# A change to a kernel

A Trainium2 kernel in Tile. Each change is traced through the code before it is run; then its result is given, and at the end why.

## The inputs

From the reference program:

~~~python
D_MODEL = 1024
BATCH = 1
SEQ = 512
DEPTH = 2
DEC_BATCH = 8
DEC_SEQ = 8
PAST_LEN = 4096
PAGE_SIZE = 128
F32 = jnp.float32
EPS = 1e-6
N_EVEN = (DEPTH + 1) // 2
N_ODD = DEPTH // 2
D_FF = 2816
GLA_H = 4
GLA_DK = D_MODEL // 16
GLA_DV = D_MODEL // 8
GLA_LOWRANK = 16
GLA_TAU = 16.0
GLA_CHUNK = 64
GLA_QK_W = GLA_H * GLA_DK
GLA_V_W = GLA_H * GLA_DV
GMLP_G = 4
GMLP_DG = D_MODEL // 8
GMLP_W = GMLP_G * GMLP_DG
GMLP_CHUNK = 128
AB_SPLITS = (GLA_QK_W, 2 * GLA_QK_W, 2 * GLA_QK_W + GLA_V_W, 2 * GLA_QK_W + 2 * GLA_V_W,
             2 * GLA_QK_W + 2 * GLA_V_W + GLA_LOWRANK, 2 * GLA_QK_W + 2 * GLA_V_W + GLA_LOWRANK + GMLP_W)
AB_IN = 2 * GLA_QK_W + 2 * GLA_V_W + GLA_LOWRANK + 2 * GMLP_W
AB_MIX = GLA_V_W + GMLP_W
ML_INNER = 2 * D_MODEL
ML_H = 4
ML_DH = ML_INNER // ML_H
ML_CONV = 4
ML_BLOCK = 4
ML_NB = ML_INNER // ML_BLOCK
ML_CHUNK = 128
kernel_name = 'hybrid_gla_gmlp_mlstm_macaron_step'
_first_inputs = setup_inputs
_narrow_inputs = setup_inputs
~~~

The reference program's inputs, by name, type and shape:

~~~text
x_prompt: float32 [1, 512, 1024]
x_sample: float32 [8, 8, 1024]
c_prompt: float32 [1, 1024]
c_sample: float32 [8, 1024]
state_gla_S: float32 [1, 8, 4, 64, 128]
state_mlstm_C: float32 [1, 8, 4, 512, 512]
state_mlstm_n: float32 [1, 8, 4, 512]
state_mlstm_m: float32 [1, 8, 4]
state_mlstm_conv: float32 [1, 8, 3, 2048]
ada_w: float32 [2, 1024, 9216]
ada_b: float32 [2, 9216]
ffn_norm: float32 [2, 2, 1024]
ffn_w_gate: float32 [2, 2, 1024, 2816]
ffn_w_up: float32 [2, 2, 1024, 2816]
ffn_w_down: float32 [2, 2, 2816, 1024]
mix_norm: float32 [2, 1024]
ab_w_in: float32 [1, 1024, 2576]
gla_w_a2: float32 [1, 16, 256]
gla_b_a: float32 [1, 256]
gla_norm: float32 [1, 128]
gmlp_norm: float32 [1, 128]
gmlp_ws: float32 [1, 4, 128, 128]
gmlp_bs: float32 [1, 4, 128]
ab_w_out: float32 [1, 1024, 1024]
ml_w_in: float32 [1, 1024, 4096]
ml_conv_w: float32 [1, 4, 2048]
ml_conv_b: float32 [1, 2048]
ml_wq: float32 [1, 512, 4, 4]
ml_wk: float32 [1, 512, 4, 4]
ml_wv: float32 [1, 512, 4, 4]
ml_w_gates: float32 [1, 6144, 8]
ml_b_gates: float32 [1, 8]
ml_norm: float32 [1, 2048]
ml_skip: float32 [1, 2048]
ml_w_out: float32 [1, 2048, 1024]
final_norm: float32 [1024]
final_ada_w: float32 [1024, 2048]
final_ada_b: float32 [2048]
~~~

## The kernel

This version passes the check below. Parts that the changes do not touch are left out, as marked.

~~~python
from contextlib import ExitStack
import numpy as np
import concourse.bass as bass
import concourse.tile as tile
from concourse import mybir
F32 = mybir.dt.float32
F32R = mybir.dt.float32r
AF = mybir.ActivationFunctionType
ALU = mybir.AluOpType
AX = mybir.AxisListType
PSUM = bass.MemoryType.PSUM
P = 128
D = 1024
KD = 8
TP = 512
NS = 8
LS = 8
TS = NS * LS
T = TP + TS
HT = T // 2
# ... lines 21 to 24 left out
MH = 4
MB = 16
# ... lines 27 to 50 left out
        yield (1024, lambda a, u=u: _lhs(a[key][0][u * 256:(u + 1) * 256, c0:c0 + 512]))
# ... lines 52 to 65 left out
def ml_units():
    yield from pair_units("ml_w_in", 0, KS)
    for f in range(2, 32):
        yield cols_unit("ml_w_in", f * P)
    for h in range(MH):
        for m in range(0, KD, 2):
            yield (KD * P, lambda a, h=h, m=m: np.concatenate([_lhs(a["ml_w_out"][0][h * 512:h * 512 + 512, c * P:c * P + P]) for c in (m, m + 1)], 1))
def all_units():
    yield from ffn_units(0, 0)
    yield from ab_units()
    yield from ffn_units(0, 1)
    yield from ffn_units(1, 0)
# ... lines 78 to 84 stand in the diff
    for name, shape in parts.items():
        n = int(np.prod(shape))
        v = t[:, c0:c0 + n]
        if len(shape) > 1:
            ax = "abcd"[:len(shape)]
            v = v.rearrange(f"p ({' '.join(ax)}) -> p {' '.join(ax)}", **dict(zip(ax, shape)))
# ... lines 91 to 93 left out
class Trunk:
    def __init__(self, ctx, tc, ins, outs):
        self.tc, self.nc, self.ins, self.outs = tc, tc.nc, ins, outs
# ... lines 97 to 100 left out
        self.psd = pool("psd", 2, space=PSUM)
# ... lines 102 to 110 left out
        self.ones = c.tile([P, P], F32, name="ones")
        self.ident = c.tile([P, P], F32, name="ident")
        self.eps = c.tile([P, 1], F32, name="eps")
        self.cs = c.tile([P, KD, 32], F32, name="cs")
        self.units, self.pieces, off = [], [], 0
        for u, (n, _) in enumerate(all_units()):
# ... lines 117 to 126 left out
        self.queue = []
# ... lines 128 to 134 left out
    def w_split(self, upto):
        nc = self.nc
        while self.n_split < min(upto, len(self.pieces)):
# ... lines 138 to 140 left out
            hi = self.wp.tile([P, 512], F32R, name="whi", tag="whi", bufs=4)
            lo = self.wp.tile([P, 512], F32R, name="wlo", tag="wlo", bufs=4)
# ... lines 143 to 155 left out
        mm = self.nc.tensor.matmul
# ... lines 157 to 160 left out
        ps = self.psd.tile([P, 2, 512], F32, name="psd", tag="psd")
# ... lines 162 to 174 left out
        for _ in self.dense_gen(xs, order, box.append):
            pass
        return box[0]
    def dense_pair(self, xs, order):
        ps = [self.psd.tile([P, 2, 512], F32, name="psd", tag="psd") for _ in range(2)]
        for j0 in range(0, len(order), 4):
            ws = [self.piece(), self.piece()]
# ... lines 182 to 232 left out
        for _ in range(n):
# ... lines 234 to 243 left out
    def log_exp(self):
        self.nc.scalar.preload_act_table_set("natural_log_exp_and_others")
    def rsqrt(self, out, in_, scale, tmp):
        self.nc.scalar.activation(tmp, in_, AF.Ln, bias=self.eps[:tmp.shape[0]], scale=scale)
        self.nc.scalar.activation(out, tmp, AF.Exp, scale=-0.5)
# ... lines 249 to 254 left out
    def ps1(self):
        return self.psc.tile([P, 512], F32, name="psc", tag="psc")
    def ss_tiles(self):
        return [self.ps1() for _ in range(2)]
    def norm(self, s, ss, hook=None, last=False, mid=None):
        with self.tc.tile_pool(name=f"norm{s}", bufs=1, reuse_waits="tile") as pool:
# ... lines 261 to 263 left out
        tt = nc.vector.tensor_tensor
# ... lines 265 to 268 left out
        nc.scalar.activation(rstd, rstd, AF.Exp, scale=-0.5)
# ... lines 270 to 308 left out
        t = self.work.tile([P, TS], F32, name="xs", tag="xs")
# ... lines 310 to 312 left out
    def ada_pool(self, ctx, name, bufs, stop):
        self.adap = ctx.enter_context(self.tc.tile_pool(name=name, bufs=bufs, reuse_waits="tile"))
        self.adas = self.adap
        self.ada_ahead, self.ada_stop = bufs - 1, stop
# ... lines 317 to 321 left out
    def ffn(self, l, i, ss, fills, gap):
# ... lines 323 to 325 left out
        self.norm(s, ss, mid=self.ffn_mid)
        with ExitStack() as ctx:
            hp = ctx.enter_context(self.tc.tile_pool(name=f"hp{l}{i}", bufs=1, reuse_waits="tile"))
            self.ada_pool(ctx, f"ada{l}{i}", 6, 8 * gap)
            xs = self.xk()
            f0 = 0
            v2 = lambda t: t.rearrange("p (a n) -> p a n", a=2)
# ... lines 333 to 375 left out
    def with_ada(self, gens, n, every):
        for j, _ in enumerate(x for g in gens for x in g):
            yield
            if n and j % every == every - 1:
                self.fill(1)
                n -= 1
                yield
    def pump(self, n):
        while n and self.queue:
            try:
                next(self.queue[0])
                n -= 1
            except StopIteration:
                self.queue.pop(0)
# ... lines 390 to 392 left out
    def drive(self, gen):
        for n in gen:
            self.pump(n or 0)
# ... lines 396 to 398 left out
        mm = self.nc.tensor.matmul
        acc = [self.psd.tile([P, 2, 512], F32, name="psd", tag="psd") for _ in range(2)]
        ps = [acc[i // 2][:, i % 2, :] for i in range(4)] + [self.ps1()[:TS]]
# ... lines 402 to 411 left out
    def mixer0(self, ss):
        nc = self.nc
        tt, act = nc.vector.tensor_tensor, nc.scalar.activation
        v2 = lambda t: t.rearrange("p (a n) -> p a n", a=2)
        xs = self.xk()
        done = set()
        with ExitStack() as ctx:
            pool = lambda name: self.tc.tile_pool(name=name, bufs=1, reuse_waits="tile")
# ... lines 420 to 430 left out
            def ev_q(b, w):
                def evac(ps):
                    act(v2(qk[:, b, w]), ps[:, :, :HT], AF.Copy, scale=1.0 if w else 0.125)
                    done.add((b, w))
                return evac
            qks = [self.dense_gen(xs, KS, ev_q(b, w)) for b in range(2) for w in range(2)]
            with pool("m0a") as ea:
                self.queue = [self.rows_gen(ev_v)] + qks
                self.drive(self.gla_gates(ea, ss, z, lh, ll, vr, vrs))
            masks = self.load(c, "masks", [P, 7, P])
            bmask = self.load(c, "bmask", [TS, NS])
# ... lines 442 to 448 stand in the diff
                    done.add("g%d" % h)
                return evac
            def ev_u(g):
                def evac(ps):
                    tt(out=v2(z[:, g]), in0=v2(z[:, g]), in1=ps[:, :, :HT], op=ALU.mult)
                return evac
# ... lines 455 to 461 stand in the diff
                self.pump_until(lambda: (1, 1) in done)
                for n, y in enumerate(self.gla(c, w2, lh, ll, vr, vrs, masks, bmask, qk, v, o, 1)):
                    yield y
                    if n == 14:
                        self.pump_until(lambda: "g3" in done)
                        act(sg, sg, AF.Silu)
                        self.log_exp()
                        yield 2
                        yield from self.gla_post(w2, o, sg, gln, (0, 1))
# ... lines 471 to 484 left out
    def gla_gates(self, w2, ss, z, lh, ll, vr, vrs):
        nc = self.nc
        tt, act, mm = nc.vector.tensor_tensor, nc.scalar.activation, nc.tensor.matmul
# ... lines 488 to 512 left out
        for _ in rows:
# ... lines 514 to 557 left out
    def gla_post(self, w2, o, sg, gln, heads):
        nc = self.nc
        tt, act, mm = nc.vector.tensor_tensor, nc.scalar.activation, nc.tensor.matmul
# ... lines 561 to 574 left out
        ss = self.ss_tiles()
# ... lines 576 to 583 left out
    def load(self, pool, name, shape, dtype=F32):
# ... lines 585 to 587 left out
    def gla(self, c, w2, lh, ll, vr, vrs, masks, bmask, qk, v, o, b):
        nc = self.nc
        tt, act, mm = nc.vector.tensor_tensor, nc.scalar.activation, nc.tensor.matmul
# ... lines 591 to 615 left out
        def scores(i, b, hh, ke, qe):
# ... lines 617 to 619 left out
            at = lambda j: ps[j // 4][:n, j % 4, :n]
# ... lines 621 to 631 left out
        def out(i, b, sc, ke, qe, dec):
# ... lines 633 to 649 left out
            pk = self.ps1()
            nc.tensor.transpose(pk[:n, :P], ke[:, nl, :n], self.ident)
            kt = w2.tile([P, P], F32, name="kt", tag="kt", bufs=2)
            nc.scalar.copy(kt[:n], pk[:n, :P])
            yield 1
            if i < 4:
                pd = self.ps1()
# ... lines 657 to 667 left out
            pd = self.ss_tiles()
# ... lines 669 to 676 left out
            for x in range(2):
                sx = s0[:, 4 * x:4 * x + 4].rearrange("p b v -> p (b v)")
# ... lines 679 to 693 left out
    def start(self):
        nc = self.nc
        ins = self.ins
# ... lines 697 to 717 left out
    def phase(self, name):
        return self.tc.tile_pool(name=name, bufs=1, reuse_waits="tile")
# ... lines 720 to 723 left out
    def mixer1(self, ss):
        nc = self.nc
        with ExitStack() as ctx:
            r = ctx.enter_context(self.phase("m1r"))
            self.ml = cut(self.load(r, "ml", [P, sum(int(np.prod(s)) for s in ML.values())]), ML)
            self.rq = r.tile([P, TP], F32, name="rq")
            self.qm = r.tile([P, 200], F32, name="qm")
            self.ca = r.tile([P, 6, 4], F32, name="ca")
            self.em = r.tile([P, 6, 4], F32, name="em")
            self.wc = r.tile([P, 4, 4], F32, name="wc")
            self.wr = r.tile([P, 4, 64], F32, name="wr")
            self.ds = r.tile([P, 4, 2, 32], F32, name="ds")
# ... lines 736 to 742 stand in the diff
            self.n_bx, self.bx = 0, {}
            with ExitStack() as c1:
                self.operands(c1, "xb")
                self.norm(4, ss, mid=lambda: self.w_split(3))
                self.ml_in(c1.enter_context(self.phase("m1a")))
            with self.phase("m1x") as xp:
                hz = xp.tile([P, 4, 2, T], F32R, name="hz")
                with self.phase("m1p") as p:
                    self.ml_heads(p, hz)
                with ExitStack() as c2:
# ... lines 753 to 755 left out
                    xs = self.halves(hz)
# ... lines 757 to 767 left out
    def ml_in(self, w1):
        nc, ml = self.nc, self.ml
        tt, act, mm = nc.vector.tensor_tensor, nc.scalar.activation, nc.tensor.matmul
        stt = nc.vector.scalar_tensor_tensor
        gp = nc.gpsimd
        v2 = lambda t: t.rearrange("p (a n) -> p a n", a=2)
        sm = lambda t: t.rearrange("p (b t) -> p b t", b=NS)
        mw = cut(self.load(w1, "mlw", [P, sum(int(np.prod(s)) for s in MW.values())]), MW)
# ... lines 776 to 791 stand in the diff
        xs = self.xk()
        def xm_block(f, ps):
            xm = w1.tile([P, T], F32, name="xm", tag="xm", bufs=4)
            xms[f] = xm
            act(v2(xm), ps[:, :, :HT], AF.Copy)
            y = w1.tile([P, T], F32, name="cy", tag="cy", bufs=2)
            cw = ml["cw"][:, f]
            nc.vector.tensor_scalar(out=y[:, :TP], in0=xm[:, :TP], scalar1=cw[:, 3:4], scalar2=None, op0=ALU.mult)
            for j in range(1, 4):
                stt(out=y[:, j:TP], in0=xm[:, :TP - j], scalar=cw[:, 3 - j:4 - j], in1=y[:, j:TP], op0=ALU.mult, op1=ALU.add)
            ext = w1.tile([P, NS, 11], F32, name="ext", tag="ext", bufs=2)
            gp.tensor_copy(ext[:, :, :3], mw["hist"][:, f])
            gp.tensor_copy(ext[:, :, 3:], sm(xm[:, TP:]))
            ys = sm(y[:, TP:])
            gp.tensor_scalar(out=ys, in0=ext[:, :, 3:], scalar1=cw[:, 3:4], scalar2=None, op0=ALU.mult)
            for j in range(1, 4):
                stt(out=ys, in0=ext[:, :, 3 - j:11 - j], scalar=cw[:, 3 - j:4 - j], in1=ys, op0=ALU.mult, op1=ALU.add)
# ... lines 809 to 816 stand in the diff
                    b = f + j // 2
                    x = (xms[b] if j % 2 else xck[:, b])[:, a * HT:(a + 1) * HT]
                    mm(pg[a][32 * j:32 * j + 32, :HT], wg[:, j % 2, b, :], x, start=f == 0, stop=f == MB - 2)
        for f in range(MB):
            if f == 0:
                pair = self.dense_pair(xs, KS)
                if self.ada_step % 10 == 8:
                    self.fill(2)
            ps = pair[f] if f < 2 else self.dense(xs, KS)
# ... lines 826 to 831 stand in the diff
            if f == 0:
                gates(MB - 2)
            zs = w1.tile([P, T], F32, name="zs", tag="cy", bufs=2)
            act(v2(zs), ps[:, :, :HT], AF.Silu)
            zp = w1.tile([P, 2, T], F32, name="zp", tag="zp", bufs=2)
            nc.vector.tensor_scalar(out=zp[:, 0], in0=zs, scalar1=ml["gn"][:, f:f + 1], scalar2=None, op0=ALU.mult)
            stt(out=zp[:, 1], in0=xck[:, f], scalar=ml["skip"][:, f:f + 1], in1=zs, op0=ALU.mult, op1=ALU.mult)
            h, k = divmod(f, 4)
            for a in range(2):
                nc.sync.dma_start(self.szp[h, :, :, k, a].rearrange("t p n -> p t n"), zp[:, a, :TP].rearrange("p (t n) -> p t n", n=P))
# ... lines 842 to 847 stand in the diff
    def ml_rows(self, w, pg):
        nc, ml = self.nc, self.ml
        tt, act, mm = nc.vector.tensor_tensor, nc.scalar.activation, nc.tensor.matmul
        ts, cp = nc.vector.tensor_scalar, nc.vector.tensor_copy
        v2 = lambda t: t.rearrange("p (a n) -> p a n", a=2)
        sm = lambda t: t.rearrange("p (b t) -> p b t", b=NS)
        row = lambda name: w.tile([P, T], F32, name=name, tag="xm", bufs=4)
# ... lines 855 to 857 left out
        ones, brk = [w.tile([P, T], F32, name=n) for n in ("seg1", "seg2")]
# ... lines 859 to 864 left out
        for dst, sel, bias in ((f, "self", "gbf"), (ig, "seli", "gbi")):
# ... lines 866 to 871 left out
        act(lf, lf, AF.Exp, scale=-1.0)
# ... lines 873 to 877 left out
        tt(out=a, in0=ig, in1=F, op=ALU.subtract)
        yield
        nc.vector.tensor_tensor_scan(M, brk, a, 0.0, ALU.add, ALU.max)
        tt(out=sm(M[:, TP:]), in0=sm(M[:, TP:]), in1=ml["m0"].unsqueeze(2).to_broadcast([P, NS, LS]), op=ALU.max)
        m = lf
        tt(out=m, in0=F, in1=M, op=ALU.add)
# ... lines 884 to 896 left out
        tt(out=sm(qm[:, :64]), in0=ml["m0"].unsqueeze(2).to_broadcast([P, NS, LS]), in1=sm(M[:, TP:]), op=ALU.subtract)
        cp(qm[:, 64:72], qm[:, LS - 1:64:LS])
        ts(out=qm[:, 72:136], in0=M[:, TP:], scalar1=-1.0, scalar2=None, op0=ALU.mult)
        tt(out=sm(qm[:, 136:]), in0=sm(a[:, TP:]), in1=M[:, TP + LS - 1::LS].unsqueeze(2).to_broadcast([P, NS, LS]), op=ALU.subtract)
        rs = w.tile([P, NS, 4, LS], F32, name="rs")
        nc.gpsimd.memset(rs, 0.0)
        rep = lambda t, g, n: sm(t[q(g), TP:]).unsqueeze(2).to_broadcast([32, NS, n, LS])
# ... lines 904 to 913 left out
        for ps, i0, n in ((p0, 0, 4), (p1, 4, 2)):
            pv = ps.rearrange("p (i c) -> p i c", i=4)[:, :n]
# ... lines 916 to 921 left out
        for h in range(MH):
            sel = self.ident[:, h:h + 1].to_broadcast([P, P])
            mm(p0[:, h * 72:h * 72 + 72], sel, qm[:, :72], start=True, stop=True)
            mm(p1[:, h * 64:h * 64 + 64], sel, qm[:, 72:136], start=True, stop=True)
            mm(p2[:, h * 64:h * 64 + 64], sel, qm[:, 136:], start=True, stop=True)
        act(self.wd, p0[:, :288].rearrange("p (h c) -> p h c", h=MH), AF.Exp)
        act(self.wr, p2[:, :256].rearrange("p (h c) -> p h c", h=MH), AF.Exp)
        ts(out=self.wr, in0=self.wr, scalar1=512 ** -0.5, scalar2=None, op0=ALU.mult)
        for h in range(MH):
            for x in range(2):
                nc.vector.scalar_tensor_tensor(out=self.ds[:, h, x], in0=p1[:, h * 64 + x * 32:h * 64 + x * 32 + 32], scalar=self.ca[:, 4 + x, h:h + 1],
# ... lines 933 to 946 stand in the diff
            t = self.pp.tile([P, 4, 512], F32, name="cu", tag="cu", bufs=3)
            self.nc.sync.dma_start(t, self.ins["mC"][self.n_cu])
            self.cu[self.n_cu] = t
            self.n_cu += 1
    def ml_heads(self, p, hz):
# ... lines 952 to 975 stand in the diff
            self.x_add(m, self.dense(xs, range(4)), self.gm[:, 4])
# ... lines 977 to 1031 stand in the diff
        cp(nm, pm)
        pt = self.pt
        base = (4, 7, 9)
        d = [pt[:, s, :] for s in range(4)]
        for s in range(4):
            stt(out=d[s], in0=nm[:, s * P:(s + 1) * P], scalar=self.ca[:, s, h:h + 1], in1=ml["tri"], op0=ALU.add, op1=ALU.add)
# ... lines 1038 to 1043 stand in the diff
                mm(ps[:, :TP - s * P], kt[:, j, s * P:(s + 1) * P], qt[:, j, s * P:TP], start=j == 0, stop=j == 3)
            tt(out=d[s], in0=d[s], in1=ps[:, :P], op=ALU.mult)
# ... lines 1046 to 1078 stand in the diff
            for s in range(t + 1):
                mm(pn, at(s, t), v[:, s], start=s == 0, stop=s == t)
# ... lines 1081 to 1091 stand in the diff
        nc.vector.bn_stats(out=col[:, :6], in_=pn)
        nc.vector.bn_aggr(out=col[:, 6:8], in_=col[:, :6])
        nc.vector.scalar_tensor_tensor(out=col[:, 8:9], in0=d2, scalar=EPS, in1=col[:, 7:8], op0=ALU.mult, op1=ALU.add)
        nc.scalar.activation(col[:, 9:10], col[:, 8:9], AF.Ln)
        nc.scalar.activation(col[:, 9:10], col[:, 9:10], AF.Exp, scale=-0.5)
        nc.vector.scalar_tensor_tensor(out=col[:, 10:11], in0=col[:, 6:7], scalar=-1.0, in1=col[:, 9:10], op0=ALU.mult, op1=ALU.mult)
        hn = self.t512()
# ... lines 1099 to 1110 stand in the diff
        tt = nc.vector.tensor_tensor
        pt = self.ps1().rearrange("p (k t) -> p k t", k=4)
        for k in range(4):
            nc.tensor.transpose(pt[:, k], hn[:, k * P:(k + 1) * P], self.ident)
        hz = lambda i: self.hz[:, :, i, t * P:(t + 1) * P]
        zz = lambda i: z[:, :, i]
        if t >= 4:
            x = t - 4
            q = lambda t: t.rearrange("p k (g t) -> p k g t", g=4)
            hz = lambda i: q(self.hz[:, :, i, TP + 32 * x:TP + 32 * x + 32])
            zz = lambda i: q(z[:, :, i, 32 * x:32 * x + 32])
            pt = q(pt)[:, :, :, :LS]
        tt(out=zz(0), in0=pt, in1=zz(0), op=ALU.mult)
# ... lines 1124 to 1130 stand in the diff
        for x in range(2):
            pa = self.psa.tile([P, 512], F32, name="psa", tag="psa")
            mm(pa, flat(self.pst[:, x]), self.vs[:, x], start=True, stop=False)
            for dt in range(4):
                u = h * 8 + x * 4 + dt
# ... lines 1136 to 1141 stand in the diff
                        g = 2 * g2 + i
                        rows = slice(32 * g, 32 * g + 32)
                        mm(pu[:, i], self.kc[rows, x, dt * P:(dt + 1) * P], self.vc[rows, x], start=True, stop=True)
                    for i in range(2):
# ... lines 1146 to 1192 stand in the diff
            self.operands(ctx, "xc")
            ss = self.ffn(1, 1, ss, 0, 10)
            self.norm(6, ss, lambda k, y: self.nc.sync.dma_start(self.outs["y"][k], y), last=True)
_OUTS = {"y": (KD, P, T), "gv": (TS, 512), "Sp": (2, P, P), "Ss": (2, P, NS, P), "Cp": (MH, 4, P, 512), "Cs": (32, P, 4, 512),
         "np": (P, MH, 4), "ns": (P, MH, 4, NS), "m": (MH, 9), "cv": (P, MB, 27)}
# ... lines 1198 to 1211 left out
def pack_ml(a, r):
# ... lines 1213 to 1216 left out
    g, rep, i = p // 32, p % 32 // 8, p % 8
    gi = np.arange(MH)
    sel = np.zeros((2, 4, 32, 4, 32), np.float32)
    for h in range(MH):
        sel[0, :, h, :, h] = 1
        sel[1, :, MH + h, :, h] = 1
    sel = sel.reshape(2, P, P)
    big = np.float32(-1e30)
    tg, ti = np.arange(32) // 8, np.arange(32) % 8
    w = a["ml_w_gates"][0]
    gb = a["ml_b_gates"][0]
    r["ml"] = side(ML, {
        "cw": feat(a["ml_conv_w"][0]), "cb": feat(a["ml_conv_b"][0]), "gbi": quad(gb[:MH, None]), "gbf": quad(gb[MH:, None]),
        "m0": quad(a["state_mlstm_m"][0].T), "gn": feat(a["ml_norm"][0]), "skip": feat(a["ml_skip"][0]),
# ... lines 1231 to 1237 stand in the diff
    wg = np.stack([w[m * 2048:(m + 1) * 2048].reshape(512, 4, 2 * MH)[n] for m in range(3)], 1)
    r["mlw"] = side(MW, {"wg": wg, "wb": wb, "hist": a["state_mlstm_conv"][0].reshape(NS, 3, MB, P).transpose(3, 2, 0, 1)})
# ... lines 1240 to 1246 stand in the diff
    a = {k: np.asarray(v) for k, v in a.items()}
    r = {}
    x = np.concatenate([a["x_prompt"].reshape(TP, D), a["x_sample"].reshape(TS, D)], 0)
    tr = lambda m: np.ascontiguousarray(m.T.reshape(-1, P, m.shape[0]).transpose(1, 0, 2))
    r["xT"] = tr(x)
    r["cT"] = tr(np.concatenate([a["c_prompt"], a["c_sample"]], 0))
    ada = np.concatenate([a["ada_w"][0], a["ada_w"][1], a["final_ada_w"]], 1)
    r["ada"] = np.ascontiguousarray(ada.reshape(KD, P, 10, 2048).transpose(2, 0, 1, 3)).reshape(80, P, 2048)
    r["adab"] = np.ascontiguousarray(np.concatenate([a["ada_b"][0], a["ada_b"][1], a["final_ada_b"]]).reshape(160, P).T)
# ... lines 1256 to 1269 left out
    ws = a["gmlp_ws"][0].transpose(2, 0, 1)
# ... lines 1271 to 1289 left out
def unpack(o):
    y = o["y"].reshape(D, T).T
    ss = o["Ss"].transpose(2, 0, 1, 3).reshape(NS, MH, 64, P)
    cs = o["Cs"].reshape(MH, 2, 4, P, 4, 512).transpose(1, 4, 0, 5, 2, 3).reshape(NS, MH, 512, 512)
    cp = o["Cp"].reshape(MH, 512, 512)
# ... lines 1295 to 1299 left out
def kernel(**inputs):
# ... lines 1301 to 1304 left out
    ins = {n: nc.dram_tensor(n, v.shape, mybir.dt.from_np(v.dtype), kind="ExternalInput").ap() for n, v in arrays.items()}
    outs = {n: nc.dram_tensor(n, s, F32, kind="ExternalOutput").ap() for n, s in _OUTS.items()}
# ... lines 1307 to 1310 left out
~~~

## The check

Each version is built for the chip and then run in the instruction-level simulator with its race detector on. The run must end, and the outputs must be finite and agree with the reference within bounds. A version can fail by a data race, a semaphore race, a deadlock, NaN or inf, wrong values, a read of memory that it has not written, or a refusal by the build. The simulator fills memory that was never written with NaN and refuses most reads of bytes that still belong to an earlier tile. Tile gives a tile its slot at its first write; tiles of one tag take their slots in the order in which the code first writes them, while other ready work may be reordered; a deadlock over slots is found when the kernel is built. The race detector takes semaphore waits and drains, with what follows from them, as order. Queue order serves between TensorE's matmuls and transposes, except in the row-tile case below; on another engine it does not order a compute instruction's write after an earlier compute instruction's read, whatever the distance. It also counts as data races, when nothing orders them, two engines on one PSUM bank and 32-partition quadrant, reads included; two matmuls from different row tiles of one tiling mode into one bank and quadrant; and two Pool instructions in which different Q7 cores both read or both write the same 16 partitions, the cores being counted from each operand's start partition. A wait on an engine's compute instruction covers its earlier compute instructions. Most reads of SBUF or PSUM bytes last written under another tensor's name are refused, padding included.

## Change 1, to the kernel above

~~~diff
--- before.py
+++ after.py
@@ -78,7 +78,7 @@
     yield from ml_units()
     yield from ffn_units(1, 1)
 ML = {"cw": (16, 4), "cb": (16,), "gbi": (1,), "gbf": (1,), "m0": (8,), "gn": (16,), "skip": (16,), "nT": (4, 4, 8), "seli": (128,), "self": (128,),
-      "tri": (128,), "neg": (32,), "sel": (4,), "dsel": (4,), "lok": (1,), "lov": (1,)}
+      "tri": (128,), "neg": (32,), "sel": (4,), "lok": (1,), "lov": (1,)}
 MW = {"wg": (3, 16, 4, 8), "wb": (3, 16, 4), "hist": (16, 8, 3)}
 def cut(t, parts):
     out, c0 = {}, 0
@@ -442,7 +442,7 @@
             gln = self.load(c, "gln", [P, 1])
             sg = c.tile([P, 4, T], F32, name="sg")
             o = c.tile([P, 4, T], F32, name="o")
-            self.ada_pool(ctx, "adam0", 2, 8 * 7)
+            self.ada_pool(ctx, "adam0", 2, 8 * 5)
             def ev_g(h):
                 def evac(ps):
                     nc.vector.tensor_copy(v2(sg[:, h]), ps[:, :, :HT])
@@ -455,7 +455,7 @@
             self.ada_prefetch()
             self.fill(2)
             rest = [self.dense_gen(xs, KS, ev_g(h)) for h in range(4)] + [self.dense_gen(xs, KS, ev_u(g)) for g in range(4)]
-            self.queue.append(self.with_ada(rest, 20, 3))
+            self.queue.append(self.with_ada(rest, 0, 3))
             def core(w2):
                 self.pump_until(lambda: (0, 1) in done)
                 yield from self.gla(c, w2, lh, ll, vr, vrs, masks, bmask, qk, v, o, 0)
@@ -736,7 +736,8 @@
             self.wd = r.tile([P, 4, 72], F32, name="wd")
             self.np_ = r.tile([P, MH, 4], F32, name="np")
             self.ns = r.tile([P, MH, 4, NS], F32, name="ns")
-            self.sx = self.tc.dram_tile([MB, P, 2, T], F32, name="sx")
+            self.sx = self.tc.dram_tile([MB, P, 2, TP], F32, name="sx")
+            self.sxs = self.tc.dram_tile([P, MB, 2, TS], F32, name="sxs")
             self.szp = self.tc.dram_tile([MH, 4, P, 4, 2, P], F32, name="szp")
             self.szs = self.tc.dram_tile([MH, P, 4, 2, TS], F32, name="szs")
             self.bp = ctx.enter_context(self.phase("m1b"))
@@ -776,16 +777,17 @@
         wg = w1.tile([P, 2, MB, 32], F32, name="wg")
         wt = w1.tile([P, MB, 8], F32, name="wt")
         gp.memset(wg, 0.0)
-        for dst, mat in ((0, 0), (0, 1), (1, 2)):
+        def gate_weights(dst, mat):
             for o in range(4):
                 d = wg[:, dst, :, :8]
                 first = o == 0 and mat != 1
                 t = d if first else wt
-                gp.tensor_tensor(out=t, in0=mw["wg"][:, mat, :, o, :], in1=mw["wb"][:, mat, :, o].unsqueeze(2).to_broadcast([P, MB, 8]), op=ALU.mult)
+                tt(out=t, in0=mw["wg"][:, mat, :, o, :], in1=mw["wb"][:, mat, :, o].unsqueeze(2).to_broadcast([P, MB, 8]), op=ALU.mult)
                 if not first:
-                    gp.tensor_tensor(out=d, in0=d, in1=t, op=ALU.add)
+                    tt(out=d, in0=d, in1=t, op=ALU.add)
         self.adas = w1
         xck = w1.tile([P, MB, T], F32, name="xck")
+        xms_ = w1.tile([P, MB, TS], F32, name="xms")
         cvo = w1.tile([P, MB, 27], F32, name="cvo")
         xms = {}
         pg = self.ss_tiles()
@@ -809,8 +811,9 @@
             act(xck[:, f], y, AF.Silu, bias=ml["cb"][:, f:f + 1])
             gp.tensor_copy(cvo[:, f, :3], xm[:, TP - 3:TP])
             gp.tensor_copy(cvo[:, f, 3:].rearrange("p (b t) -> p b t", b=NS), ext[:, :, 8:])
-            nc.sync.dma_start(self.sx[f, :, 0], xm)
-            nc.sync.dma_start(self.sx[f, :, 1], xck[:, f])
+            gp.tensor_copy(xms_[:, f], xm[:, TP:])
+            nc.sync.dma_start(self.sx[f, :, 0], xm[:, :TP])
+            nc.sync.dma_start(self.sx[f, :, 1], xck[:, f, :TP])
         def gates(f):
             for a in range(2):
                 for j in range(4):
@@ -826,6 +829,10 @@
             if f >= 3 and f % 2:
                 gates(f - 3)
             xm_block(f, ps)
+            if f < 3:
+                gate_weights(*((0, 0), (0, 1), (1, 2))[f])
+        nc.sync.dma_start(self.sxs[:, :, 0], xms_)
+        nc.sync.dma_start(self.sxs[:, :, 1], xck[:, :, TP:])
         self.queue = [self.ml_rows(w1, pg)]
         for f in range(MB):
             ps = self.dense(xs, KS)
@@ -842,6 +849,7 @@
             nc.sync.dma_start(self.szs[h, :, k], zp[:, :, TP:])
             self.pump(1)
             if f == 12:
+                self.sample_load(0)
                 self.block_load(2)
         self.pump(100)
         nc.sync.dma_start(self.outs["cv"], cvo)
@@ -933,14 +941,16 @@
                                                in1=ml["neg"], op0=ALU.add, op1=ALU.add)
         act(self.ds, self.ds, AF.Exp)
         yield
+    def sample_load(self, h):
+        self.bd = self.bp.tile([P, 4, 3, P], F32, name="bd", tag="bd")
+        self.sxt = self.bp.tile([P, 4, 2, TS], F32, name="sxt", tag="sxt")
+        self.nc.sync.dma_start(self.sxt, self.sxs[:, 4 * h:4 * h + 4])
+        self.nc.sync.dma_start(self.bd, self.ins["bd"][h])
     def block_load(self, upto):
         while self.n_bx < min(upto, MB):
-            f = self.n_bx
-            bx = self.bp.tile([P, 2, T], F32, name="bx", tag="bx", bufs=2)
-            bd = self.bp.tile([P, 3, P], F32, name="bd", tag="bd", bufs=2)
-            self.nc.sync.dma_start(bx, self.sx[f])
-            self.nc.sync.dma_start(bd, self.ins["bd"][f])
-            self.bx[f] = bx, bd
+            bx = self.bp.tile([P, 2, TP], F32, name="bx", tag="bx", bufs=2)
+            self.nc.sync.dma_start(bx, self.sx[self.n_bx])
+            self.bx[self.n_bx] = bx
             self.n_bx += 1
     def c_load(self, upto):
         while self.n_cu < min(upto, 32):
@@ -952,24 +962,43 @@
         nc = self.nc
         self.pp = p
         self.n_cu, self.cu = 0, {}
+        self.log_exp()
         self.c_load(3)
         t = lambda name, shape, dt=F32: p.tile(shape, dt, name=name)
         self.xp = [t(f"xp{i}", [P, 2, 2, 4, 4, 8]) for i in range(2)]
-        self.qt, self.kt = t("qt", [P, 4, T]), t("kt", [P, 4, T])
-        self.ktp, self.qp = t("ktp", [P, 4, 2, 4, 32]), t("qp", [P, 4, 2, 4, 32])
+        self.qt, self.kt, self.qs = t("qt", [P, 4, TP]), t("kt", [P, 4, TP]), t("qs", [P, 4, TS])
+        self.ktp, self.qp, self.nq = t("ktp", [P, 4, 2, 4, 32]), t("qp", [P, 4, 2, 4, 32]), t("nq", [P, 2, 4, 32])
         self.v, self.wk = t("v", [P, 4, 512]), t("wk", [P, 4, 512])
         self.vs = t("vs", [P, 2, 512])
         self.kc, self.vc = t("kc", [P, 2, 512], F32R), t("vc", [P, 2, 512], F32R)
         self.pt = t("pt", [P, 10, P])
         self.pst = t("pst", [P, 2, 4, 32])
-        for z in (*self.xp, self.ktp, self.qp, self.pst):
+        self.zst = t("zst", [P, 4, 2, TS])
+        self.selr = t("selr", [P, 4], F32R)
+        nc.vector.tensor_copy(self.selr, self.ml["sel"])
+        for z in (*self.xp, self.ktp, self.qp, self.nq, self.pst):
             nc.gpsimd.memset(z, 0.0)
         self.hz = hz
+        self.stack(0, 0)
+        self.stack(0, 1)
+        self.qo, self.qu, self.qn = [], [], []
         for h in range(MH):
-            self.drive(self.ml_head(h))
-            self.pump(10 ** 6)
+            for what in self.ml_head(h):
+                for w in what:
+                    self.pump1({"o": self.qo, "u": self.qu, "n": self.qn}[w])
+            self.pump1(self.qo)
             if h < MH - 1:
-                self.queue.append(self.ml_out())
+                self.qo.append(self.ml_out())
+        for q in (self.qn, self.qu):
+            while q:
+                self.pump1(q)
+    def pump1(self, q):
+        while q:
+            try:
+                next(q[0])
+                return
+            except StopIteration:
+                q.pop(0)
     def ml_out(self):
         xs = self.halves(self.hz)
         for m in range(KD):
@@ -977,55 +1006,104 @@
             yield
     def t512(self):
         return self.pp.tile([P, 512], F32, name="t512", tag="t512", bufs=3)
+    def ml_sample(self, h):
+        nc, ml = self.nc, self.ml
+        tt, act, mm = nc.vector.tensor_tensor, nc.scalar.activation, nc.tensor.matmul
+        stt, gp = nc.vector.scalar_tensor_tensor, nc.gpsimd
+        sm = lambda t: t.rearrange("p (b t) -> p b t", b=NS)
+        flat = lambda t: t.rearrange("p g t -> p (g t)")
+        pad = lambda t: t.rearrange("p x g t -> p (x g) t")[:, :, :LS]
+        bd, sx = self.bd, self.sxt
+        pk, pv = [self.psd.tile([P, 2, 512], F32, name="psd", tag="psd") for _ in range(2)]
+        pq = self.ps1().rearrange("p (j w n) -> p j w n", j=4, w=2)
+        for j in range(4):
+            for w in range(2):
+                mm(pq[:, j, w], bd[:, j, w], sx[:, j, 1], start=True, stop=True)
+        for j in range(4):
+            xp = self.xp[j % 2]
+            if j > 1:
+                self.stack(h, j)
+            xpf = lambda w, x: xp[:, w, x].rearrange("p g r t -> p (g r t)")
+            c = slice(j * P, (j + 1) * P)
+            for x in range(2):
+                mm(pk[:, x, c], xpf(1, x), bd[:, j, 1], start=True, stop=True)
+                mm(pv[:, x, c], xpf(0, x), bd[:, j, 2], start=True, stop=True)
+        yield "u"
+        nc.sync.dma_start(self.zst, self.szs[h])
+        act(self.qs, pq[:, :, 0], AF.Copy)
+        for j in range(4):
+            act(pad(self.ktp[:, j]), sm(pq[:, j, 1]), AF.Copy, scale=512 ** -0.5)
+        qw = self.t512()[:, :256].rearrange("p (j n) -> p j n", j=4)
+        tt(out=qw, in0=self.qs, in1=self.wd[:, h, :64].unsqueeze(1).to_broadcast([P, 4, TS]), op=ALU.mult)
+        for j in range(4):
+            gp.tensor_copy(pad(self.qp[:, j]), sm(qw[:, j]))
+        pr = self.t512()[:, :256].rearrange("p (j n) -> p j n", j=4)
+        tt(out=pr.rearrange("p j (b t) -> p j b t", b=NS), in0=qw.rearrange("p j (b t) -> p j b t", b=NS),
+           in1=ml["nT"][:, h].unsqueeze(3).to_broadcast([P, 4, NS, LS]), op=ALU.mult)
+        nc.vector.tensor_reduce(out=pad(self.nq), in_=pr.rearrange("p j (b t) -> p b t j", b=NS), axis=AX.X, op=ALU.add)
+        for dst, ps, lo in ((self.kc, pk, "lok"), (self.vc, pv, "lov")):
+            for x in range(2):
+                hi = self.t512()
+                act(hi.bitcast(F32R), ps[:, x], AF.Copy)
+                stt(out=dst[:, x], in0=hi, scalar=ml[lo], in1=ps[:, x], op0=ALU.mult, op1=ALU.add)
+        act(self.vs, pv, AF.Copy)
+        yield "n"
+        ps = self.ps1()
+        for x in range(2):
+            for j in range(4):
+                mm(ps[:, x * 32:x * 32 + 32], flat(self.ktp[:, j, x]), self.qs[:, j, x * 32:x * 32 + 32], start=j == 0, stop=j == 3)
+        for x in range(2):
+            tt(out=self.pst[:, x, :, :LS], in0=ps[:, x * 32:x * 32 + 32].rearrange("p (g t) -> p g t", g=4),
+               in1=self.ds[:, h, x].rearrange("p (g t) -> p g t", g=4), op=ALU.mult)
+        yield "oo"
+        pd = self.ps1()
+        for x in range(2):
+            mm(pd[:, x:x + 1], flat(self.pst[:, x]), self.ones[:, :1], start=True, stop=False)
+            mm(pd[:, x:x + 1], flat(self.nq[:, x]), self.ones[:, :1], start=False, stop=True)
+        self.qu.append(self.ml_units(h, self.ml_den(pd[:, :2], self.em[:, 4:, h])))
+        yield "o"
+    def stack(self, h, j):
+        xp = self.xp[j % 2]
+        rep = lambda w: xp[:, w].rearrange("p x g r t -> p (x g) r t")[:, :, :3]
+        row3 = lambda t: t.rearrange("p (b t) -> p b t", b=NS).unsqueeze(2).to_broadcast([P, NS, 3, LS])
+        self.nc.scalar.activation(rep(0), row3(self.sxt[:, j, 0]), AF.Copy)
+        self.nc.vector.tensor_tensor(out=rep(1), in0=row3(self.sxt[:, j, 1]), in1=row3(self.wr[:, h]), op=ALU.mult)
+    def ml_den(self, pd, em):
+        n = pd.shape[1]
+        den = self.pp.tile([P, 8], F32, name="den", tag="den", bufs=3)
+        self.nc.vector.tensor_copy(den[:, 4:4 + n], pd)
+        self.nc.vector.tensor_tensor(out=den[:, :n], in0=den[:, 4:4 + n], in1=den[:, 4:4 + n], op=ALU.mult)
+        self.nc.vector.tensor_tensor(out=den[:, :n], in0=den[:, :n], in1=em, op=ALU.max)
+        return den
     def ml_head(self, h):
         nc, ml = self.nc, self.ml
         tt, act, mm = nc.vector.tensor_tensor, nc.scalar.activation, nc.tensor.matmul
-        stt, cp, gp = nc.vector.scalar_tensor_tensor, nc.vector.tensor_copy, nc.gpsimd
-        v2 = lambda t: t.rearrange("p (a n) -> p a n", a=2)
-        sm = lambda t: t.rearrange("p (b t) -> p b t", b=NS)
-        flat = lambda t: t.rearrange("p g t -> p (g t)")
-        qt, kt, ktp, qp, v, wk, vs, kc, vc = self.qt, self.kt, self.ktp, self.qp, self.v, self.wk, self.vs, self.kc, self.vc
-        K = 512 ** -0.5
+        stt, cp = nc.vector.scalar_tensor_tensor, nc.vector.tensor_copy
+        qt, kt, v, wk = self.qt, self.kt, self.v, self.wk
+        self.block_load(4 * h + 2)
+        yield from self.ml_sample(h)
+        i4 = lambda t: t.rearrange("p (i c) -> p i c", c=P)
         for j in range(4):
             f = 4 * h + j
-            self.block_load(f + 2)
-            bx, bd = self.bx.pop(f)
-            xp = self.xp[f % 2]
-            xs = self.pp.tile([P, TS], F32, name="xw", tag="xw", bufs=1)
-            pad = lambda w: xp[:, w].rearrange("p x g r t -> p (x g) r t")[:, :, :3]
-            row3 = lambda t: sm(t).unsqueeze(2).to_broadcast([P, NS, 3, LS])
-            gp.tensor_copy(pad(0), row3(bx[:, 0, TP:]))
-            gp.tensor_tensor(out=xs, in0=bx[:, 1, TP:], in1=self.wr[:, h], op=ALU.mult)
-            gp.tensor_copy(pad(1), row3(xs))
-            xpf = lambda w, x: xp[:, w, x].rearrange("p g r t -> p (g r t)")
-            pq, pk = [self.psd.tile([P, 2, 512], F32, name="psd", tag="psd") for _ in range(2)]
-            pv, pw, px = self.ps1(), self.ps1(), self.ps1()
-            for i, ps in ((0, pq), (1, pk)):
-                for a in range(2):
-                    mm(ps[:, a, :HT], bd[:, i], bx[:, 1, a * HT:(a + 1) * HT], start=True, stop=True)
-            act(v2(qt[:, j]), pq[:, :, :HT], AF.Copy)
-            act(v2(kt[:, j]), pk[:, :, :HT], AF.Copy, scale=K)
+            bx, bd = self.bx.pop(f), self.bd
+            pq = self.psd.tile([P, 2, 512], F32, name="psd", tag="psd")
+            pv, pk = self.ss_tiles()
             for i in range(4):
-                mm(pv[:, i * P:(i + 1) * P], bx[:, 0, i * P:(i + 1) * P], bd[:, 2], start=True, stop=True)
+                mm(pv[:, i * P:(i + 1) * P], bx[:, 0, i * P:(i + 1) * P], bd[:, j, 2], start=True, stop=True)
             for i in range(4):
-                mm(pw[:, i * P:(i + 1) * P], bx[:, 1, i * P:(i + 1) * P], bd[:, 1], start=True, stop=True)
-            for x in range(2):
-                mm(px[:, x * P:(x + 1) * P], xpf(1, x), bd[:, 1], start=True, stop=True)
-                mm(px[:, (x + 2) * P:(x + 3) * P], xpf(0, x), bd[:, 2], start=True, stop=True)
+                mm(pk[:, i * P:(i + 1) * P], bx[:, 1, i * P:(i + 1) * P], bd[:, j, 1], start=True, stop=True)
+            mm(pq[:, 0], bd[:, j, 0], bx[:, 1], start=True, stop=True)
+            mm(pq[:, 1], bd[:, j, 1], bx[:, 1], start=True, stop=True)
             c = slice(j * P, (j + 1) * P)
-            i4 = lambda t: t.rearrange("p (i c) -> p i c", c=P)
             act(v[:, :, c], i4(pv), AF.Copy)
-            tt(out=wk[:, :, c], in0=i4(pw), in1=self.wc[:, :, h].unsqueeze(2).to_broadcast([P, 4, P]), op=ALU.mult)
-            hi = self.pp.tile([P, 512], F32R, name="hi", tag="hi", bufs=1)
-            act(hi, px, AF.Copy)
-            act(vs[:, :, c], i4(px[:, 256:]), AF.Copy)
-            for dst, w0, lo in ((kc, 0, "lok"), (vc, 256, "lov")):
-                stt(out=dst[:, :, c], in0=i4(hi[:, w0:w0 + 256]).bitcast(F32), scalar=ml[lo], in1=i4(px[:, w0:w0 + 256]), op0=ALU.mult, op1=ALU.add)
-            gp.tensor_copy(ktp[:, j].rearrange("p x g t -> p (x g) t")[:, :, :LS], sm(kt[:, j, TP:]))
-            tt(out=qp[:, j].rearrange("p x g t -> p (x g) t")[:, :, :LS], in0=sm(qt[:, j, TP:]), in1=sm(self.wd[:, h, :64]), op=ALU.mult)
-            yield 2
-        self.pump(100)
-        zs = {t: self.z_load(h, t) for t in range(3)}
+            tt(out=wk[:, :, c], in0=i4(pk), in1=self.wc[:, :, h].unsqueeze(2).to_broadcast([P, 4, P]), op=ALU.mult)
+            act(qt[:, j], pq[:, 0], AF.Copy)
+            act(kt[:, j], pq[:, 1], AF.Copy, scale=512 ** -0.5)
+            self.block_load(f + 3)
+            yield "ou"
+        if h + 1 < MH:
+            self.sample_load(h + 1)
+        zs = {t: self.z_load(h, t) for t in range(2)}
         pm = self.ps1()
         mm(pm, self.ident[:, 32 + h:33 + h].to_broadcast([P, P]), self.rq, start=True, stop=True)
         nm = self.t512()
@@ -1038,6 +1116,8 @@
         act(pt[:, :4], pt[:, :4], AF.Exp)
         for s in range(3):
             act(pt[:, base[s]:base[s] + 3 - s].rearrange("p i t -> p (i t)"), nm[:, (s + 1) * P:], AF.Exp, bias=self.ca[:, s, h:h + 1])
+        yield "o"
+        self.qn.append(self.ml_state(h))
         for s in range(4):
             ps = self.ps1()
             for j in range(4):
@@ -1046,33 +1126,13 @@
             if s < 3:
                 r = pt[:, base[s]:base[s] + 3 - s].rearrange("p i t -> p (i t)")
                 tt(out=r, in0=r, in1=ps[:, P:TP - s * P], op=ALU.mult)
-            yield 0
-        ps = self.ps1()
-        for x in range(2):
-            for j in range(4):
-                mm(ps[:, x * 32:x * 32 + 32], ktp[:, j, x].rearrange("p g t -> p (g t)"), qt[:, j, TP + x * 32:TP + x * 32 + 32], start=j == 0, stop=j == 3)
-        for x in range(2):
-            tt(out=self.pst[:, x, :, :LS], in0=ps[:, x * 32:x * 32 + 32].rearrange("p (g t) -> p g t", g=4),
-               in1=self.ds[:, h, x].rearrange("p (g t) -> p g t", g=4), op=ALU.mult)
+            yield "u" if s % 2 else ""
         at = lambda s, t: pt[:, t] if s == t else pt[:, base[s] + t - s - 1]
-        one = self.ones[:, :1]
         pd = self.ps1()
         for t in range(4):
             for s in range(t + 1):
-                mm(pd[:, t:t + 1], at(s, t), one, start=s == 0, stop=s == t)
-        for x in range(2):
-            mm(pd[:, 4 + x:5 + x], flat(self.pst[:, x]), one, start=True, stop=True)
-            for j in range(4):
-                mm(pd[:, 6 + 4 * x:10 + 4 * x], flat(qp[:, j, x]), ml["nT"][:, h, j, 4 * x:4 * x + 4], start=j == 0, stop=j == 3)
-        den = self.pp.tile([P, 16], F32, name="den", tag="den", bufs=2)
-        cp(den[:, :14], pd[:, :14])
-        dx = den[:, 6:14].rearrange("p (x g) -> p x g", x=2)
-        tt(out=dx, in0=dx, in1=ml["dsel"].unsqueeze(1).to_broadcast([P, 2, 4]), op=ALU.mult)
-        nc.vector.tensor_reduce(out=den[:, 14:], in_=dx, axis=AX.X, op=ALU.add)
-        tt(out=den[:, 4:6], in0=den[:, 4:6], in1=den[:, 14:], op=ALU.add)
-        tt(out=den[:, :6], in0=den[:, :6], in1=den[:, :6], op=ALU.mult)
-        tt(out=den[:, :6], in0=den[:, :6], in1=self.em[:, :, h], op=ALU.max)
-        self.queue += [self.ml_units(h, den, zs), self.ml_state(h)]
+                mm(pd[:, t:t + 1], at(s, t), self.ones[:, :1], start=s == 0, stop=s == t)
+        den = self.ml_den(pd[:, :4], self.em[:, :4, h])
         prev = None
         for t in range(4):
             pn = self.ps1()
@@ -1081,11 +1141,14 @@
             hn = self.ml_norm(pn, den[:, t:t + 1])
             if prev:
                 self.ml_post(*prev)
-                zs[t + 2] = self.z_load(h, t + 2)
-            prev = hn, t, zs[t]
-            yield 3
+                if t < 3:
+                    zs[t + 1] = self.z_load(h, t + 1)
+            prev = hn, t, zs.pop(t)
+            if t == 2 and h + 1 < MH:
+                self.stack(h + 1, 0)
+                self.stack(h + 1, 1)
+            yield ("u", "n", "u", "nn")[t]
         self.ml_post(*prev)
-        yield 0
     def ml_norm(self, pn, d2):
         nc = self.nc
         col = self.pp.tile([P, 16], F32, name="col", tag="col", bufs=4)
@@ -1099,12 +1162,8 @@
         nc.scalar.activation(hn, pn, AF.Identity, bias=col[:, 10:11], scale=col[:, 9:10])
         return hn
     def z_load(self, h, t):
-        z = self.pp.tile([P, 4, 2, P], F32, name="zt", tag="zt", bufs=3)
-        if t < 4:
-            self.nc.sync.dma_start(z, self.szp[h, t])
-        else:
-            z = z.rearrange("p k a n -> p (k a n)")[:, :8 * TS].rearrange("p (k a n) -> p k a n", k=4, a=2)
-            self.nc.sync.dma_start(z, self.szs[h])
+        z = self.pp.tile([P, 4, 2, P], F32, name="zt", tag="zt", bufs=2)
+        self.nc.sync.dma_start(z, self.szp[h, t])
         return z
     def ml_post(self, hn, t, z):
         nc = self.nc
@@ -1124,7 +1183,7 @@
         tt(out=zz(0), in0=zz(0), in1=zz(1), op=ALU.add)
         nc.scalar.copy(hz(0), zz(0))
         tt(out=hz(1), in0=zz(0), in1=hz(0).bitcast(F32), op=ALU.subtract)
-    def ml_units(self, h, den, zs):
+    def ml_units(self, h, den):
         nc = self.nc
         mm = nc.tensor.matmul
         flat = lambda t: t.rearrange("p g t -> p (g t)")
@@ -1136,6 +1195,8 @@
                 cu = self.cu.pop(u)
                 for g in range(4):
                     mm(pa[32 * g:32 * g + 8, :], self.qp[:, dt, x, g, :LS], cu[:, g], start=False, stop=dt == 3)
+                if dt == 3:
+                    hn = self.ml_norm(pa, den[:, x:x + 1])
                 for g2 in range(2):
                     pu = self.psd.tile([P, 2, 512], F32, name="psd", tag="psd")
                     for i in range(2):
@@ -1146,47 +1207,42 @@
                         g = 2 * g2 + i
                         dec = self.wd[:, h, 64 + 4 * x + g:65 + 4 * x + g]
                         nc.vector.scalar_tensor_tensor(out=cu[:, g], in0=cu[:, g], scalar=dec, in1=pu[:, i], op0=ALU.mult, op1=ALU.add)
-                nc.sync.dma_start(self.outs["Cs"][u], cu)
+                nc.gpsimd.dma_start(self.outs["Cs"][u], cu)
                 if u >= 1:
                     self.c_load(u + 3)
                 yield
-            hn = self.ml_norm(pa, den[:, 4 + x:5 + x])
+            self.ml_post(hn, 4 + x, self.zst)
+    def ml_state(self, h):
+        nc = self.nc
+        mm = nc.tensor.matmul
+        ws = self.t512()
+        for s in range(1, 4):
+            nc.gpsimd.tensor_tensor(out=ws, in0=ws if s > 1 else self.wk[:, 0], in1=self.wk[:, s], op=ALU.add)
+        for g in range(4):
+            pc = self.ps1()
+            for s in range(4):
+                mm(pc, self.v[:, s, g * P:(g + 1) * P], self.wk[:, s], start=s == 0, stop=s == 3)
+            cs = self.t512()
+            nc.scalar.copy(cs, pc)
+            nc.gpsimd.dma_start(self.outs["Cp"][h, g], cs)
+            if g == 0:
+                ps = self.ps1()
+                for j in range(4):
+                    mm(ps[:, j:j + 1], ws[:, j * P:(j + 1) * P], self.ones[:, :1], start=True, stop=True)
+                    for x in range(2):
+                        mm(ps[:, 8 + j * 8 + 4 * x:12 + j * 8 + 4 * x], self.kc[:, x, j * P:(j + 1) * P], self.selr, start=True, stop=True)
+                nc.vector.tensor_copy(self.np_[:, h], ps[:, :4])
+                ns = self.ns[:, h]
+                nc.vector.tensor_tensor(out=ns, in0=self.ml["nT"][:, h], in1=self.wd[:, h, 64:72].unsqueeze(1).to_broadcast([P, 4, NS]), op=ALU.mult)
+                nc.vector.tensor_tensor(out=ns, in0=ns, in1=ps[:, 8:40].rearrange("p (j b) -> p j b", j=4), op=ALU.add)
             yield
-            while 4 not in zs:
-                yield
-            self.ml_post(hn, 4 + x, zs[4])
-    def ml_state(self, h):
-        nc = self.nc
-        mm = nc.tensor.matmul
-        for g2 in range(2):
-            pc = self.psd.tile([P, 2, 512], F32, name="psd", tag="psd")
-            for i in range(2):
-                g = 2 * g2 + i
-                for s in range(4):
-                    mm(pc[:, i], self.v[:, s, g * P:(g + 1) * P], self.wk[:, s], start=s == 0, stop=s == 3)
-            for i in range(2):
-                cs = self.t512()
-                nc.scalar.copy(cs, pc[:, i])
-                nc.sync.dma_start(self.outs["Cp"][h, 2 * g2 + i], cs)
-            yield
-        ps = self.ps1()
-        for j in range(4):
-            for s in range(4):
-                mm(ps[:, j:j + 1], self.wk[:, s, j * P:(j + 1) * P], self.ones[:, :1], start=s == 0, stop=s == 3)
-            for x in range(2):
-                mm(ps[:, 8 + j * 8 + 4 * x:12 + j * 8 + 4 * x], self.kc.bitcast(F32)[:, x, j * P:(j + 1) * P], self.ml["sel"], start=True, stop=True)
-        nc.vector.tensor_copy(self.np_[:, h], ps[:, :4])
-        ns = self.ns[:, h]
-        nc.vector.tensor_tensor(out=ns, in0=self.ml["nT"][:, h], in1=self.wd[:, h, 64:72].unsqueeze(1).to_broadcast([P, 4, NS]), op=ALU.mult)
-        nc.vector.tensor_tensor(out=ns, in0=ns, in1=ps[:, 8:40].rearrange("p (j b) -> p j b", j=4), op=ALU.add)
-        yield
     def run(self):
         with ExitStack() as ctx:
             self.operands(ctx, "xa")
             ss = self.start()
             ss = self.ffn(0, 0, ss, 20, 4)
             ss = self.mixer0(ss)
-            ss = self.ffn(0, 1, ss, 0, 8)
+            ss = self.ffn(0, 1, ss, 20, 8)
             ss = self.ffn(1, 0, ss, 0, 9)
         ss = self.mixer1(ss)
         with ExitStack() as ctx:
@@ -1231,7 +1287,7 @@
         "nT": a["state_mlstm_n"][0].reshape(NS, MH, 4, P).transpose(3, 1, 2, 0), "seli": sel[0], "self": sel[1],
         "tri": np.where(p[:, None] <= p[None, :], 0, big),
         "neg": np.where((rep[:, None] == 0) & (g[:, None] == tg) & (i[:, None] <= ti), 0, big),
-        "sel": (g[:, None] == gi) & np.isin(rep, (0, 2))[:, None], "dsel": g[:, None] == gi,
+        "sel": (g[:, None] == gi) & np.isin(rep, (0, 2))[:, None],
         "lok": np.where(rep == 2, -1, 0)[:, None], "lov": np.where(rep == 1, -1, 0)[:, None]})
     n = 32 * np.arange(MB)[None, :] + (p // 4)[:, None]
     wb = np.stack([a[k][0].reshape(MB, P, 4).transpose(1, 0, 2) for k in ("ml_wq", "ml_wk", "ml_wv")], 1)
@@ -1240,7 +1296,7 @@
     bd = np.zeros((MB, 32, 4, 3, 32, 4), np.float32)
     for m, k in enumerate(("ml_wq", "ml_wk", "ml_wv")):
         bd[:, np.arange(32), :, m, np.arange(32), :] = a[k][0].reshape(MB, 32, 4, 4).transpose(1, 0, 2, 3)
-    r["bd"] = bd.reshape(MB, P, 3, P)
+    r["bd"] = np.ascontiguousarray(bd.reshape(MH, 4, P, 3, P).transpose(0, 2, 1, 3, 4))
     c = a["state_mlstm_C"][0].reshape(2, 4, MH, 512, 4, P)
     r["mC"] = np.ascontiguousarray(c.transpose(2, 0, 4, 5, 1, 3)).reshape(32, P, 4, 512)
 def pack(a):
~~~

### Trace

1. Hunks in order.
- `ML` drops `dsel`; the host "ml" pack drops it too.
- mixer0: `ada_pool` stop 56 to 40, `with_ada` fills 20 to 0. In `run`, `ffn(0, 1)` fills 0 to 20.
- `sx` shrinks to TP columns; a new DRAM tile `sxs` [P, 16, 2, 64] appears.
- `ml_in`: gate weights move from Pool to DVE, after `xm_block` of f = 0, 1, 2. New tile `xms_`, two DMAs to `sxs`, and `sample_load(0)` at f == 12.
- `bp` pool: single-slot `bd` and `sxt` per head; `bx` loses its sample columns.
- `ml_heads`: three queues; new `qs`, `nq`, `zst`, `selr`.
- New `ml_sample`, `stack`, `ml_den`; `ml_head`, `z_load` (2 slots), `ml_units` and `ml_state` are reworked.
- Host `bd` is regrouped per head.

2. Ada budget. Is any fill lost? Mixer0 gives up 20 and `ffn(0, 1)` gains 20. The stop falls by 16 chunks. The test `ada_step % 10 == 8` suggests ten steps per eight chunks, so 20 fills equal 16 chunks, which matches 56 - 40. `ffn(0, 1)` keeps its stop of 64. Sublayer 2 uses columns 6144 to 9215 of 20480, that is groups 3 and 4 of 2048, and 40 chunks cover groups 0 to 4. The bodies of `fill` and `ada_prefetch` are left out, so only this arithmetic can be checked, and it balances.

3. Gate weights. Does `gates` read `wg` too soon? It first runs at f = 3 with `gates(0)`. `gate_weights` ran at f = 0 (0,0), f = 1 (0,1) and f = 2 (1,2). With mat 0, `first` writes `d`; with mat 1 everything is added; dst 1 starts on mat 2. The columns past 8 come from `gp.memset(wg, 0.0)`. All are written in code before the read.

4. `sxs`. All 16 slices of `xms_` are written inside the f loop by `gp.tensor_copy(xms_[:, f], xm[:, TP:])`, and the stores follow the loop. `sxs[:, 4 * h:4 * h + 4]` is [P, 4, 2, 64], the shape of `sxt`. Host `bd` becomes (4, P, 4, 3, P), so `ins["bd"][h]` fits [P, 4, 3, P].

5. Space. `bp` was 2·4608 + 2·1536 = 12288 bytes and is now 2·4096 + 6144 + 2048 = 16384. `xms_` adds 4096 in m1a, so that phase grows by 8 KiB; its total cannot be formed from the printed lines. In m1p, `qt`/`kt` lose 2048, `qs`, `nq` and `zst` add 4096, `zt` loses 4096, and `hi` and `xw` lose 2304, so with `bp` the phase is about level. The m1a growth remains a modest risk.

6. `bx` slots, two. Head 0 starts with blocks 0 and 1. After the reads of f, `block_load(f + 3)` loads f + 2 into the slot of f. At f = 3 block 5 is loaded and 4 is already there, so the next head's `block_load(6)` does nothing. At f = 15 the count stops at 16. `bd` and `sxt` have one slot; `sample_load(h + 1)` comes after the j loop, the last reader of `bd`, and after `stack(h, 3)`. `stack(h + 1, ...)` at t == 2 reads the new `sxt`.

7. Is there a `psd` cycle? `ml_sample` fills both `psd` slots with `pk` and `pv`, then does `yield "u"` before evacuating. If that pump ran a unit, its `pu` would wait for a slot, while the slot's release needs the `stt` into `kc`, which must wait for `pu`'s read of the old `kc`. That would be a deadlock, so the u pumps need counting. After `qu.append`, one head yields four u in the j loop, two at s = 1 and 3, and two at t = 0 and 2: eight. `ml_units` yields 2·4 = 8 times. The ninth pump, in the next `ml_sample`, runs only `self.ml_post(hn, 5, self.zst)` and ends. No `pu` is created there. For h = 0 the queue is empty. The count is exact and the cycle does not form.

8. The same pump and `zst`, `qp`, `vs`, `pst`. The DMA into `zst` and the new writes come in code after the ninth pump, so the previous head's units have all read their operands. That `ml_post` takes a `psc` tile while `pq` is held. The old code held `pv`, `pw` and `px` written before their evacuations; `pt` needs just one slot besides `pq`, and `pq`'s evacuations depend on nothing after `pt`.

9. n pumps. `ml_state(h)` runs g = 0 at t = 1, g = 1 and 2 at t = 3, and g = 3 at the next sample's "n". `kc` is read only at g = 0, before the next overwrite. `v` and `wk` are overwritten only in the next j loop, after g = 3. At the following t = 1, the exhausted generator is popped and `pump1` continues with the new one.

10. o pumps. "oo", "o", four in the j loop and one after Exp make eight, equal to KD; the ninth is `self.pump1(self.qo)`. `ml_out(h - 1)` thus reads `hz` before the first new `ml_post` of head h, at s = 1. The last post of h - 1 precedes its first read. Weight pieces are still taken head by head.

11. `t512`, three slots. `hn` of x = 0 lives from the fourth u to s = 1, beside `nm`: two. At t = 1 live tiles are hn1, `ws` and `cs`: three, and `ws` and `cs` are freed by PE and DMA. At t = 2, hn2 and hn of x = 1; at t = 3, hn3 is third, then hn2 is posted and each `cs` rotates through that slot. The next sample posts hn of x = 1 before `qw`. No waiter stands in front of its own release.

12. Other rings. `den` has 3: the sample's lives until unit 7, the head's until t = 3. `zt` has 2: tiles 0 and 1, then tile 2 after post 0 and tile 3 after post 1. `cu` has 3: units 0 to 2 first, then `c_load(u + 3)` from u = 1, always a unit ahead.

13. Values. `nq` sums qw·n over j; its matmul with `ones` sums over partitions, giving q·n on row 32g + t, which replaces the masked `dsel` path. Both matmuls of a column of `pd` form one group, closed before the next start clears the bank's bits. The padding rows of `nq` are zeroed by the memset, and `max` with `em` still applies. `kc` keeps rep 0 rounded and rep 2 as the remainder, so `selr` with F32R sums the same hi and lo. `xp` rep 3 keeps its zero.

14. Operand legality. Pool touches only SBUF: `qw`, `wk`, `ws`, `xm`. PSUM reads go to ACT or DVE, one PSUM input each. `stack` and `pr` use three free dims, as `ml_post` does for t >= 4. `pq` is 4·2·64 = 512 fp32 and each `psd` half takes 512 columns, one bank per matmul.

15. Weighing. No fault is met. The riskiest new access is `pu` against `pk`/`pv` and `kc`, closed by the eight `yield`s of `ml_units` against eight u pumps. What remains is the 8 KiB growth in m1a and the unseen ada code. The forecast is a pass.

Verdict before the run: it passes the check (chance of passing: 77 in 100).

### Result

The version passed the check.

## Why change 1 passed

A near version read memory that it had not written, or went out of bounds:

~~~text
RuntimeError: Attempt to read data for sbuf tensor whi_24735 (id: 2697) accessed memory that's potentially conflicting with
  - whi_24611 (line 141, 
~~~

From that version to this one (the hunks that bear on the fault; 16 others are left out):

~~~diff
--- before.py
+++ after.py
@@ -984,9 +988,9 @@
                     self.pump1({"o": self.qo, "u": self.qu, "n": self.qn}[w])
             self.pump1(self.qo)
+            if h < MH - 1:
+                self.qo.append(self.ml_out())
         for q in (self.qn, self.qu):
             while q:
                 self.pump1(q)
-            if h < MH - 1:
-                self.qo.append(self.ml_out())
     def pump1(self, q):
         while q:
~~~

The weight stream is where it could most easily have broken. `all_units()` fixes one order, in which `ml_units` yields `ml_w_out` for every head, and each dense call takes the next piece whatever it holds. The passing version appends `self.ml_out()` inside the head loop under `if h < MH - 1`, so heads 0 to 2 each get their 8 calls `self.dense(xs, range(4))`, pumped one at a time, before the last head's projection.

The near version had the same `if` inside `for q in (self.qn, self.qu)`, after the head loop. There `h` is already 3, so `3 < 3` is false and nothing is ever appended. Three heads' output projections, 24 dense calls, are skipped, and every later consumer takes pieces meant for an earlier one.

The message reports a read of `whi_24735` on bytes last written under `whi_24611`, both tiles of the weight ring. Likely a consumer read more of its tile than the piece it received had written. The piece widths and the reading line are left out, so the exact pair is not pinned. The deciding rule, that most reads of bytes last written under another tensor's name are refused, comes from the check and the message. The consumption order comes from the code.

On a chip. No chip run of this version is shown, and a pass in the simulator leaves that open.

The trace in hindsight. The forecast was right. Step 10 decided it: it counts eight `o` pumps against eight yields of `ml_out`, the ninth retiring the generator, and sees that pieces are "still taken head by head", though it never names the placement of the append as the risk.

Step 9 says "`kc` is read only at g = 0". That is true of `ml_state` only; `ml_units` also reads `self.kc[rows, x, ...]` in all eight units. Step 7's count covers those reads.

Step 2 rests on the left-out `fill` and `ada_prefetch`. The pass settles for the simulator its ada doubt and step 5's doubt about 8 KiB of growth in m1a.

To carry over. When work that draws from one ordered weight stream is moved into queued generators, check that each generator is appended inside the loop whose variable guards it, and that its calls together take all the weights the host packs for them (here 8 dense calls a head, against 4 units of two column blocks each).
